# A change to a kernel

A Trainium2 kernel in raw Bass. Each change is traced through the code before it is run; then its result is given, and at the end why.

## The inputs

From the reference program:

~~~python
D_MODEL = 1024
BATCH = 1
SEQ = 512
DEPTH = 2
D_MIX = D_MODEL
D_FF = 4 * D_MODEL
NORM_EPS = 1e-5
SHORT_CONV = 4
ATT_HEAD_DIM = 64
ATT_Q_HEADS = (D_MIX // 2) // ATT_HEAD_DIM
ATT_KV_HEADS = ATT_Q_HEADS // 4
ATT_WINDOW = 128
ROPE_THETA = 500000.0
ROPE_DIM = ATT_HEAD_DIM // 4
ML_HEADS = 4
ML_V_DIM = (D_MIX // 2) // ML_HEADS
ML_QK_DIM = ML_V_DIM // 2
ML_CHUNK = 128
ML_NORM_EPS = 1e-6
SSM_HEAD_DIM = 64
SSM_HEADS = (D_MIX // 2) // SSM_HEAD_DIM
SSM_GROUPS = 2
SSM_STATE = 128
SSM_CHUNK = 128
RW_HEAD_DIM = 64
RW_HEADS = (D_MIX // 2) // RW_HEAD_DIM
RW_DECAY_LORA = 64
RW_AAA_LORA = 64
RW_GATE_LORA = 128
RW_LN_EPS = 64e-5
N_EVEN = (DEPTH + 1) // 2
N_ODD = DEPTH // 2
ATT_Q_W = ATT_Q_HEADS * ATT_HEAD_DIM
ATT_KV_W = ATT_KV_HEADS * ATT_HEAD_DIM
ML_QK_W = ML_HEADS * ML_QK_DIM
ML_V_W = ML_HEADS * ML_V_DIM
EVEN_IN = ATT_Q_W + 2 * ATT_KV_W + 2 * ML_QK_W + 2 * ML_V_W + 2 * ML_HEADS
EVEN_OUT = ATT_Q_W + ML_V_W
SSM_INNER = SSM_HEADS * SSM_HEAD_DIM
~~~

The reference program's inputs, by name, type and shape:

~~~text
x: float32 [1, 512, 1024]
mix_norm: float32 [2, 1024]
mlp_norm: float32 [2, 1024]
w_up: float32 [2, 1024, 4096]
w_down: float32 [2, 4096, 1024]
e_w_in: float32 [1, 1024, 2312]
e_w_out: float32 [1, 1024, 1024]
att_sinks: float32 [1, 8]
ml_conv_w: float32 [1, 4, 512]
ml_conv_b: float32 [1, 512]
ml_i_bias: float32 [1, 4]
ml_f_bias: float32 [1, 4]
ml_norm: float32 [1, 512]
o_w_in: float32 [1, 1024, 3336]
o_w_out: float32 [1, 1024, 1024]
ssm_conv_w: float32 [1, 4, 1024]
ssm_conv_b: float32 [1, 1024]
ssm_dt_bias: float32 [1, 8]
ssm_a_log: float32 [1, 8]
ssm_d: float32 [1, 8]
ssm_norm: float32 [1, 512]
rw_mu: float32 [1, 1792]
rw_w0: float32 [1, 512]
rw_w2: float32 [1, 64, 512]
rw_a0: float32 [1, 512]
rw_a2: float32 [1, 64, 512]
rw_g2: float32 [1, 128, 512]
rw_k_k: float32 [1, 512]
rw_k_a: float32 [1, 512]
rw_r_k: float32 [1, 8, 64]
rw_ln_w: float32 [1, 512]
rw_ln_b: float32 [1, 512]
final_norm: float32 [1024]
~~~

## The kernel

This version passes the check below. Parts that the changes do not touch are left out, as marked.

~~~python
from contextlib import ExitStack
import numpy as np
import concourse.bass as bass
from concourse import mybir
F32 = mybir.dt.float32
F32R = mybir.dt.float32r
ALU = mybir.AluOpType
ACT = mybir.ActivationFunctionType
AX = mybir.AxisListType
P = 128
T = 512
NT = T // P
D = 1024
KT = D // P
# ... lines 15 to 27 left out
def _const_columns():
# ... lines 29 to 39 left out
    dup = np.zeros((P, 2, P), np.float32)
    for g in range(2):
        for m in range(P):
            dup[64 * g + m % 64, g, m] = 1.0
    k = np.arange(2 * P)[None, :]
    band = np.where((k > _row) & (k <= _row + P), 0.0, NEG)
# ... lines 46 to 57 stand in the diff
    reset[:, ::P] = 0.0
    odd = [
        ("pairs", pairs),
        ("four", np.concatenate([_col < _row, _row < _col, _row <= _col, _row <= _col], 1)),
        ("reset", reset),
        ("heads", np.stack([_i // 64 == 0, _i // 64 == 1], 1)),
        ("to_head", np.concatenate([np.arange(8)[None, :] == 2 * f + _row // 64 for f in range(4)], 1)),
# ... lines 65 to 68 left out
    at, out = 0, {}
# ... lines 70 to 73 left out
MAIN_COLS, EVEN_COLS = _const_columns()
MAIN_AT, MAIN_W = _offsets(MAIN_COLS)
EVEN_AT, EVEN_W = _offsets(EVEN_COLS)
STACK_A = [("mix_norm", 16), ("mlp_norm", 16), ("final_norm", 8), ("ml_conv_w", 16), ("ml_conv_b", 4),
           ("ssm_conv_w", 32), ("ssm_conv_b", 8)]
STACK_B = [("rw_mu", 14), ("rw_w0", 4), ("rw_a0", 4), ("rw_k_k", 4), ("rw_k_a", 4), ("rw_r_k", 4)]
ROWS = [("att_sinks", 8), ("ml_i_bias", 4), ("ml_f_bias", 4), ("ssm_dt_bias", 8), ("ssm_a_log", 8), ("ssm_d", 8),
        ("ml_norm", 512), ("ssm_norm", 512), ("rw_ln_w", 512), ("rw_ln_b", 512)]
def _starts(spec):
    at, out = 0, {}
# ... lines 84 to 87 left out
A_AT, A_N = _starts(STACK_A)
B_AT, B_N = _starts(STACK_B)
# ... lines 90 to 96 left out
RW_ORDER = [12, 13] + list(range(4, 8)) + list(range(4)) + list(range(8, 12))
ODD_SLOTS = ([(O_DT, ("f", "dt"))] + [(O_XBC + P * j, ("xbc", j)) for j in range(8)]
             + [(O_Z + P * j, ("f", "z", j)) for j in range(4)] + [(O_RW + P * j, ("rw", j)) for j in RW_ORDER])
# ... lines 100 to 105 stand in the diff
            yield "soft", 0
        if j == 6:
            yield "cum", 0
            yield "rope", 4
# ... lines 110 to 145 left out
    after = {14: ("ssd_front", 0), 16: ("ssd_back", 0), 17: ("ssd_front", 1), 19: ("ssd_back", 1),
             20: ("ssd_front", 2), 22: ("ssd_back", 2), 23: ("ssd_front", 3), 25: ("ssd_back", 3)}
# ... lines 148 to 188 left out
STAGE_AT = 13056
ARENA = STAGE_AT + 2 * P
class Plan:
    def __init__(self):
        self.turns = [0] * NBANK
        self.at = {}
        self.next = 0
    def put(self, *key, bank=None, times=1):
        if bank is None:
            bank = self.next
            self.next = (self.next + 1) % NBANK
        assert key not in self.at, key
        self.at[key] = (bank, self.turns[bank])
        self.turns[bank] += times
def make_plan():
# ... lines 204 to 215 stand in the diff
                if kind == "slot":
# ... lines 217 to 224 stand in the diff
                elif kind == "att_turn":
                    put("turn", item[1], 0)
# ... lines 227 to 301 left out
def trunk(nc, dram, out):
    PLAN = make_plan()
    with ExitStack() as ctx:
        def sb(name, width):
            return ctx.enter_context(nc.sbuf_tensor(name, [P, width], F32))
        def sem(name):
            return ctx.enter_context(nc.semaphore(name))
        def cut(tile, at, *shape):
            n = int(np.prod(shape))
            v = tile[:, at:at + n]
            if len(shape) == 2:
                v = v.rearrange("p (a b) -> p a b", b=shape[1])
            if len(shape) == 3:
                v = v.rearrange("p (a b c) -> p a b c", b=shape[1], c=shape[2])
            return v
        ps = ctx.enter_context(nc.psum_tensor("ps", [P, NBANK, BANK], F32))
        h_t = sb("h", KT * T)
        y_t = sb("y_mix", KT * T)
# ... lines 320 to 324 left out
        main_t = sb("main", MAIN_W)
        cols_t = sb("cols", A_N + B_N)
# ... lines 327 to 329 left out
        with ExitStack() as inner:
            hn_hi = sbr(inner, "hn_hi", KT * T)[:, :].rearrange("p (k t) -> p k t", t=T)
            hn_lo = sbr(inner, "hn_lo", KT * T)[:, :].rearrange("p (k t) -> p k t", t=T)
# ... lines 333 to 337 left out
        rms_t = sb("rms", T)[:, :]
        relu_t = sb("relu", 2 * T)[:, :].rearrange("p (a t) -> p a t", a=2)
# ... lines 340 to 345 left out
        ident, ones, upper, blocks = const("ident"), const("ones"), const("upper"), const("blocks")
        eps = const("eps")
        def col_a(name, i):
            return cols_t[:, A_AT[name] + i:A_AT[name] + i + 1]
        def col_b(name, i):
            return cols_t[:, A_N + B_AT[name] + i:A_N + B_AT[name] + i + 1]
        def row(name, width):
            return rows_t[:, R_AT[name]:R_AT[name] + width]
        def over(ap, axis, n):
# ... lines 355 to 357 left out
            return v.to_broadcast(shape)
        def h8(ap):
            return ap.rearrange("p (c d) -> p c d", d=64)
        bank_full = [sem(f"bank_full{b}") for b in range(NBANK)]
        bank_free = [sem(f"bank_free{b}") for b in range(NBANK)]
# ... lines 363 to 369 stand in the diff
        stack_in = sem("stack_in")
        rows_in = sem("rows_in")
        lora_in = sem("lora_in")
        out_done = sem("out_done")
        dve_step = sem("dve_step")
        act_step = sem("act_step")
        stack_zero = sem("stack_zero")
        squared = sem("squared")
# ... lines 378 to 384 stand in the diff
            return ps[:, PLAN.at[key][0], :]
        def free(eng, *key):
            b, turn = PLAN.at[key]
            if turn:
                eng.wait_ge(bank_free[b], turn)
            return ps[:, b, :]
        def full(eng, *key):
            b, turn = PLAN.at[key]
            eng.wait_ge(bank_full[b], turn + 1)
            return ps[:, b, :]
        def drained(eng, *key):
            b, turn = PLAN.at[key]
            eng.wait_ge(bank_free[b], turn + 1)
        def full_sem(*key):
            return bank_full[PLAN.at[key][0]]
        def free_sem(*key):
            return bank_free[PLAN.at[key][0]]
        base = {}
        n_slots = 0
        for layer in range(2):
# ... lines 405 to 411 left out
        for layer in range(2):
# ... lines 413 to 425 left out
        even_t = take(EVEN_W)
        def even_const(name):
            at, w = EVEN_AT[name]
            return even_t[:, at:at + w]
        x_tok_in = rwkv_raw[:, 0:NT * D].rearrange("p (n d) -> p n d", n=NT)
# ... lines 431 to 433 left out
        f_tile = [cut(rwkv_raw, 2048, 2, T), cut(y_t, 3072, 2, T)]
        k_dup = take(2, P + T)
        v_dup = take(NT + 1, 2, P)
        conv_at = pos[0]
        conv_in = take(4, T + 3)
# ... lines 439 to 444 stand in the diff
        k_w = cut(arena, conv_at, NT, 256)
        w_ml = cut(late, 0, 4, 4, P)
        k_keep = cut(rwkv_raw, 0, 2, 512)
        dg = cut(arena, conv_at + 1024, 2, 4 * P)
        mtmp = cut(rwkv_raw, 3072, 2, 4 * P)
        qkw = cut(rwkv_raw, 2048, 2, 4 * P)
        n_sb = cut(rwkv_raw, 4096, 2, 2, 129 * 2)
# ... lines 452 to 454 left out
        def tiny(*shape):
            at = sm_at[0]
            sm_at[0] += int(np.prod(shape))
            assert sm_at[0] <= 640
            return cut(small, at, *shape)
        a_mx, a_nm, a_se, a_rs, a_es, a_l = (tiny(3, 4) for _ in range(6))
        fg, af, lf, li, gg, gmax, cmx, mx, marr, mm, dfa, dfb, wi_arg, em_arg = (tiny(NT, 4) for _ in range(14))
# ... lines 462 to 467 stand in the diff
        pos[0] = 0
        z_tok = take(NT, 512)
# ... lines 470 to 506 left out
        wa2 = lora[:, 0:512]
        g2 = lora[:, 512:1024]
# ... lines 509 to 526 left out
                 "kkraw inv_zero inv_filled omka_ready f_scaled x_out_right root_inverted sub_turned k_gained "
                 "kk_inverted tilde_kr o_gained y_ml_gated affine_made ml_normed affine_step").split()
        S = {n: sem(n) for n in names}
# ... lines 530 to 537 stand in the diff
                sp.dma_start(raw_w[:, n % RING], src).then_inc(w_full[n % RING], 16)
# ... lines 539 to 544 stand in the diff
                up = dram["w_up"][layer].rearrange("(k p) c -> p k c", p=P)
                down = dram["w_down"][layer].rearrange("(k p) c -> p k c", p=P)
                b0 = base["mlp", layer]
                with sp.Fori(0, 4) as i:
                    for s in range(16):
                        sp.wait_ge(w_cut, i * 16 + (b0 + s - RING + 1))
                        src = (up[:, :, bass.ds(i * (KT * SW) + s * SW, SW)] if s < 8 else
                               down[:, bass.ds(i * KT, KT), (s - 8) * SW:(s - 7) * SW])
                        sp.dma_start(raw_w[:, (b0 + s) % RING], src).then_inc(w_full[(b0 + s) % RING], 16)
            for t in range(NT):
                sp.wait_ge(S["x_out"], t + 1)
                sp.wait_ge(S["x_out_right"], t + 1)
                sp.dma_start(out[0, t * P:(t + 1) * P, :], arena[:, t * D:(t + 1) * D]).then_inc(out_done, 16)
            sp.wait_ge(out_done, 16 * NT)
        @block.gpsimd
        def _(pool):
# ... lines 561 to 563 left out
            for tile, spec, at in ((arena[:, STAGE_AT:STAGE_AT + P], STACK_A, A_AT),
                                   (arena[:, STAGE_AT + P:STAGE_AT + 2 * P], STACK_B, B_AT)):
                for name, n in spec:
                    a = dram[name]
                    axes = " ".join("abcd"[:len(a.shape)])
                    flat = a.rearrange(axes + " -> (" + axes + ")") if len(a.shape) > 1 else a
# ... lines 570 to 582 stand in the diff
            for layer in range(2):
                for n in range(base["in", layer], base["mlp", layer]):
                    pool.wait_ge(w_high, n + 1)
# ... lines 586 to 627 left out
        N_STACK = len(STACK_A) + len(STACK_B)
        stage_a, stage_b = arena[:, STAGE_AT:STAGE_AT + P], arena[:, STAGE_AT + P:STAGE_AT + 2 * P]
        @block.tensor
        def _(pe):
            mm = nc.tensor.matmul
            def close(ins, *key):
                ins.then_inc(full_sem(*key), 1)
            def turn(key, parts):
                o = free(pe, *key)
                for j, src in enumerate(parts):
                    ins = nc.tensor.transpose(o[:, j * P:(j + 1) * P], src, ident)
# ... lines 639 to 645 stand in the diff
                    o, (a_hi, a_lo), (b_hi, b_lo) = pairs(k)
                    mm(o, a_hi, b_hi, start=(k == 0), stop=False)
# ... lines 648 to 656 left out
            def operand_ready(phase):
                return lambda k: pe.wait_ge(normed, KT * phase + k + 1)
# ... lines 659 to 691 left out
            def even():
                dup = even_const("dup").rearrange("p (g m) -> p g m", g=2)
                turned = 0
                for item in even_front():
                    kind, u = item[0], item[1]
                    n, g = (u // 2, u % 2) if kind in ("score", "att_out") else (None, None)
                    if kind == "slot":
                        project_in(0, u)
# ... lines 700 to 705 stand in the diff
                        close(mm(free(pe, "rope", u), even_const("rot"), qk_raw[:, u, :], start=True, stop=True),
                              "rope", u)
                    elif kind == "dup":
                        pe.wait_ge(S["rope_done"], 1)
                        close(mm(free(pe, "dup", u), dup[:, u, :], k_rot, start=True, stop=True), "dup", u)
                    elif kind == "score":
                        if u == 0:
                            drained(pe, "dup", 1)
                            drained(pe, "dup", 0)
# ... lines 715 to 728 left out
                    elif kind == "att_out":
                        o = free(pe, "att", u)
                        for blk in range(2):
                            drained(pe, "turn", u, blk)
                            ins = mm(o, v_dup[:, n + blk, g, :], att_pt[:, u % 2, blk, :],
                                     start=(blk == 0), stop=(blk == 1))
# ... lines 735 to 740 stand in the diff
                        close(mm(o[:, 16:32], ones, lf_, start=True, stop=True), "cum", 0)
                    elif kind in ("g_row", "m_row"):
                        pe.wait_ge(S["g_diag" if kind == "g_row" else "m_diag"], u + 1)
                        close(mm(free(pe, kind, u), ones, dg[:, u % 2, :], start=True, stop=True), kind, u)
# ... lines 745 to 788 left out
            def odd():
# ... lines 790 to 887 left out
                for item in rwkv_chunks():
# ... lines 889 to 984 left out
                    else:
                        drained(pe, "rk_tok", n)
                        drained(pe, "rb_tok", n)
                        o = free(pe, "s_rw", n)
# ... lines 989 to 992 left out
                        close(ins, "s_rw", n)
                pe.wait_ge(S["y_rw_ready"], NT)
# ... lines 995 to 1015 stand in the diff
            close(ins, "norm", 4)
            pe.wait_ge(normed, KT * 7)
# ... lines 1018 to 1021 left out
        def _(act):
            steps = [0]
            A = nc.scalar.activation
            def link(ins):
                steps[0] += 1
                ins.then_inc(act_step, 1)
                act.wait_ge(act_step, steps[0])
            def drain(dst, *key, src=None, scale=1.0):
                o = full(act, *key)
                A(dst, o if src is None else src, ACT.Copy, scale=scale).then_inc(free_sem(*key), 1)
            next_slot = [0]
            def high_part(n):
                A(w_hi[:, n % CUT], raw_w[:, n % RING], ACT.Copy).then_inc(w_high, 1)
            def cut_next():
                n = next_slot[0]
                if n == n_slots:
                    return
                next_slot[0] += 1
                act.wait_ge(w_full[n % RING], 16 * (n // RING + 1))
                if n >= CUT:
                    b, turn = slot_use[n - CUT]
                    act.wait_ge(bank_full[b], turn + 1)
# ... lines 1044 to 1060 stand in the diff
                for f in range(4):
                    drain(y_mix[:, 4 + f, :], turned, f)
                for f in range(4):
                    drained(act, turned, f)
                    A(hid_hi[:, 4 + f, :], y_mix[:, 4 + f, :], ACT.Copy).then_inc(high, 1)
            def high_gained(gain, j):
                k = j % KT
                A(hn_hi[:, k, :], h[:, k, :], ACT.Copy, scale=col_a(gain, j)).then_inc(high, 1)
# ... lines 1069 to 1074 left out
            def mlp(layer):
                def hidden(i, j):
                    b, t0 = PLAN.at["mlp", layer, j]
                    act.wait_ge(bank_free[b], i * 2 + (t0 + 1))
                    A(relu_t[:, j % 2, :], relu_t[:, j % 2, :], ACT.Square).then_inc(hid_square, 1)
                    act.wait_ge(hid_square, i * 8 + (32 * layer + j + 1))
                    A(hid_hi[:, j, :], relu_t[:, j % 2, :], ACT.Copy).then_inc(hid_high, 1)
# ... lines 1082 to 1094 left out
                for s in range(16):
                    cut_next()
                    if s < 8:
                        hidden(3, s)
                    else:
                        b, t0 = PLAN.at["mlp", layer, s - 8]
                        act.wait_ge(bank_free[b], t0 + 8)
# ... lines 1102 to 1120 stand in the diff
            f_count = 0
            def drain_feature(layer, key, buf):
                drain(f_tile[layer][:, buf, :], *key)
            for item in even_front():
# ... lines 1125 to 1130 stand in the diff
                    elif key[0] == "qk":
                        drain(conv_in[:, key[1], 3:], *key)
                    else:
                        drain(qk_raw[:, key[1] if key[0] == "q" else 4, :], *key)
                    cut_next()
                    if u == 7:
# ... lines 1137 to 1142 stand in the diff
                        for g in range(2):
                            ins = A(v_dup[:, 1:NT + 1, g, 64 * j:64 * j + 64], o[:, :, g, :], ACT.Copy)
                    ins.then_inc(free_sem("v_att"), 1)
                elif kind == "turn" and u[0] == "v":
                    drain(v_ml[:, :, u[1], 0:P], *u, src=bank(u).rearrange("p (n d) -> p n d", n=NT))
                elif kind == "turn" and u[0] == "o":
                    drain(column_block(o_gate, u[1]), *u, src=bank(u).rearrange("p (n d) -> p n d", n=NT))
                elif kind == "dup":
                    act.wait_ge(S["halo"], 3)
                    drain(k_dup[:, u, P:], "dup", u)
                elif kind == "att_exp":
                    b = u % 3
                    act.wait_ge(S["att_max"], u + 1)
                    for j in range(4):
                        A(att_p[b][:, j, :], att_p[b][:, j, :], ACT.Exp, bias=a_nm[:, b, j:j + 1],
                          accum_out=a_rs[:, b, j:j + 1])
                    A(a_es[:, b, :], a_se[:, b, :], ACT.Exp).then_inc(S["att_exp"], 1)
                elif kind == "att_turn":
                    for blk in range(2):
                        drain(att_pt[:, u % 2, blk, :], "turn", u, blk)
                elif kind == "att_out":
# ... lines 1164 to 1169 left out
                    ins.then_inc(free_sem("att", u), 1)
                elif kind == "soft":
                    act.wait_ge(S["soft_e"], 1)
                    link(A(af, af, ACT.Exp, scale=-1.0))
                    A(af, af, ACT.Ln, bias=1.0).then_inc(S["soft_l"], 1)
# ... lines 1175 to 1184 left out
            for a in range(2):
                drain(k_keep[:, a, :], "k_tok", a)
            for j in range(4):
                drained(act, "o", j)
            A(o_gate, o_gate, ACT.Sigmoid).then_inc(S["o_sig"], 1)
            def ml_root(n):
                act.wait_ge(S["hm_done"], n + 1)
                A(mv[:, 4 * n:4 * n + 4, 1], mv[:, 4 * n:4 * n + 4, 1], ACT.Sqrt, bias=eps[:, 1:2]).then_inc(S["ln_root"], 1)
            for n in range(NT):
                for a in range(2):
                    if n >= 2:
                        act.wait_ge(S["hm_done"], n - 1)
                    drain(n_sb[:, n % 2, a, :], "num", n, a, src=bank(("num", n, a))[:, 0:258])
# ... lines 1198 to 1207 left out
            def ssm_squares(n):
                act.wait_ge(S["z_silu"], n + 1)
                for g in range(2):
                    link(A(z_tok[:, n, g * 256:(g + 1) * 256], s_y[:, n, g * 256:(g + 1) * 256], ACT.Square,
                           accum_out=gss[:, 2 * n + g:2 * n + g + 1]))
            f_count = 0
            for item in odd_front():
                kind = item[0]
                if kind == "slot":
# ... lines 1217 to 1220 left out
                    elif key[0] == "xbc":
                        drain(xbc_in[:, key[1], 3:], *key)
                    else:
                        drain(raw[:, key[1], 1:], *key)
# ... lines 1225 to 1233 left out
                elif kind == "turn" and item[1][0] == "z":
                    key = item[1]
                    o = full(act, *key).rearrange("p (n d) -> p n d", n=NT)
                    A(column_block(z_tok, key[1]), o, ACT.Silu).then_inc(free_sem(*key), 1)
                    if key[1] == 2:
                        act.wait_ge(rows_in, 16 * len(ROWS))
# ... lines 1240 to 1248 left out
                elif kind == "ssd_front":
# ... lines 1250 to 1255 left out
                    for half in range(2):
                        act.wait_ge(S["s_masked"], 2 * n + half + 1)
                        for j in range(4):
                            c = 8 * n + 4 * half + j
                            ins = A(s_w[:, half, j * P:(j + 1) * P], s_t[:, half, j * P:(j + 1) * P], ACT.Exp,
                                    bias=nacum[:, c:c + 1])
# ... lines 1262 to 1270 left out
            A(gss, gss, ACT.Sqrt, scale=1.0 / 256, bias=eps[:, 0:1]).then_inc(S["s_root"], 1)
            act.wait_ge(S["mixed"], 14)
            o = full(act, "kk_sum")
            A(rms_t[0:8, :], o[0:8, :], ACT.Sqrt).then_inc(free_sem("kk_sum"), 1)
            def ln_root(n):
                act.wait_ge(S["ln2_var"], n + 1)
                A(lnv[:, n, :], lnv[:, n, :], ACT.Sqrt, scale=1.0 / 64, bias=eps[:, 2:3]).then_inc(S["ln2_root"], 1)
            def sub_blocks(f, par):
                o = full(act, "sub", f, par).rearrange("p (n s) -> p n s", n=NT)
                for q in range(P // SUB):
                    rows = slice(q * SUB, (q + 1) * SUB)
                    ins = A(sub_tok[rows, :, 2 * f + par::8].rearrange("p s n -> p n s"), o[rows, :, rows], ACT.Copy,
                            scale=-1.0)
                ins.then_inc(free_sem("sub", f, par), 1)
            act.wait_ge(S["omka_ready"], 1)
            for f in range(4):
                o = full(act, "decay", f)
                A(decay_s[:, f, :], o, ACT.Sigmoid, bias=col_b("rw_w0", f)).then_inc(free_sem("decay", f), 1)
                o = full(act, "a", f)
                A(a_s[:, f, :], o, ACT.Sigmoid, bias=col_b("rw_a0", f)).then_inc(free_sem("a", f), 1)
# ... lines 1291 to 1293 left out
            for f in range(4):
# ... lines 1295 to 1300 left out
                A(cum_now[:, b, :], cum_now[:, b, :], ACT.Exp, scale=DECAY_K).then_inc(S["cum_exps"], 1)
                if f == 0:
                    for i in range(4):
                        drain(y_mix[:, i, :], "y_ssm", i)
                if f == 1:
                    for n in range(NT):
                        drain(g_tok[:, n, :], "g_tok", n)
                if f == 2:
                    sub_blocks(0, 0)
                    sub_blocks(0, 1)
                    for n in range(NT):
                        drain(v_tok[:, n, :], "rv_tok", n)
            A(e_s, e_a, ACT.Exp, scale=-DECAY_K).then_inc(S["scales"], 1)
# ... lines 1314 to 1317 left out
            def turned(n):
                if n >= 2:
                    full(act, "s_rw", n - 2)
                drain(k_tok[:, n % 2, :], "rk_tok", n)
                drain(bb_tok[:, n % 2, :], "rb_tok", n)
# ... lines 1323 to 1331 left out
            for n in range(NT):
                fill_inverses(n)
                for half in range(2):
                    hs = slice(4 * half, 4 * half + 4)
                    o = full(act, "pt", n, 1, half)[0:HALF, :].rearrange("p (a t) -> p a t", a=4)
                    A(inv_q[0:HALF, hs, :], o[:, :, HALF:], ACT.Copy).then_inc(free_sem("pt", n, 1, half), 1)
                for half in range(2):
                    hs = slice(4 * half, 4 * half + 4)
                    o = full(act, "dt_", n, 1, half)[0:HALF, 0:4 * HALF].rearrange("p (a t) -> p a t", a=4)
                    A(inv_t[0:HALF, hs, HALF:], o, ACT.Copy, scale=-1.0).then_inc(free_sem("dt_", n, 1, half), 1)
                drain(rhs_sb, "rhs", n)
# ... lines 1343 to 1348 left out
                drain(neg_u, "u", n, scale=-1.0)
                drain(y_rw[:, n, :], "y", n)
# ... lines 1351 to 1358 left out
            A(token_root, o[:, 0:NT], ACT.Sqrt, scale=1.0 / D, bias=eps[:, 0:1]).then_inc(free_sem("norm", 4), 1)
            act.wait_ge(S["root_inverted"], 1)
            for t in range(NT):
                o = full(act, "result", t, 0)
                A(arena[:, t * D:t * D + 512], o, ACT.Copy, scale=token_root[:, t:t + 1]).then_inc(S["x_out"], 1)
        @block.vector
        def _(dve):
            steps = [0]
            V = nc.vector
            def link(ins):
                steps[0] += 1
# ... lines 1370 to 1376 stand in the diff
                    V.tensor_tensor(rms_t, rms_t, relu_t[:, k % 2, :], ALU.add).then_inc(summed, 1)
                else:
                    V.tensor_copy(rms_t, relu_t[:, k % 2, :]).then_inc(summed, 1)
# ... lines 1380 to 1405 stand in the diff
                        full(dve, "y_rw", f)
                for k in range(KT):
                    dve.wait_ge(high, KT * (3 * layer + 1) + k + 1)
                    V.tensor_tensor(hid_lo[:, k, :], y_mix[:, k, :], hid_hi[:, k, :].bitcast(F32), ALU.subtract
                                    ).then_inc(normed, 1)
            def low_gained(phase, gain, j):
                k = j % KT
                dve.wait_ge(high, KT * phase + k + 1)
                V.scalar_tensor_tensor(out=hn_lo[:, k, :], in0=h[:, k, :], scalar=col_a(gain, j),
                                       in1=hn_hi[:, k, :].bitcast(F32), op0=ALU.mult, op1=ALU.subtract
                                       ).then_inc(normed, 1)
            def project_out(layer):
                low_mixed(layer)
                for k in range(KT):
                    o = full(dve, "out", layer, k)
                    V.tensor_tensor(h[:, k, :], h[:, k, :], o, ALU.add).then_inc(free_sem("out", layer, k), 1)
# ... lines 1422 to 1426 left out
            def mlp(layer):
                def hidden(i):
                    for j in range(8):
                        b, t0 = PLAN.at["mlp", layer, j]
                        dve.wait_ge(bank_full[b], i * 2 + (t0 + 1))
                        V.scalar_tensor_tensor(out=relu_t[:, j % 2, :], in0=ps[:, b, :], scalar=0.0, in1=rms_t,
                                               op0=ALU.max, op1=ALU.mult).then_inc(bank_free[b], 1)
                        dve.wait_ge(hid_high, i * 8 + (32 * layer + j + 1))
                        V.tensor_tensor(hid_lo[:, j, :], relu_t[:, j % 2, :], hid_hi[:, j, :].bitcast(F32), ALU.subtract
                                        ).then_inc(hid_ready, 1)
                        dve.wait_ge(hid_ready, i * 8 + (32 * layer + j + 1))
                def add(i, j):
# ... lines 1439 to 1445 stand in the diff
                        low_gained(3, "mix_norm", 8 + j)
                    else:
                        V.tensor_scalar(y_mix[:, j, :], h[:, j, :], col_a("final_norm", j), None, ALU.mult
                                        ).then_inc(normed, 1)
# ... lines 1450 to 1459 left out
            def conv(dst, src, w, b, i, tiles, signal):
                link(V.tensor_scalar(dst, src[:, 0:T], col_a(w, i), col_a(b, i), ALU.mult, ALU.add))
                for tap in range(1, 4):
                    ins = V.scalar_tensor_tensor(out=dst, in0=src[:, tap:tap + T], scalar=col_a(w, tap * tiles + i),
                                                 in1=dst, op0=ALU.mult, op1=ALU.add)
                    if tap < 3:
# ... lines 1466 to 1475 stand in the diff
            V.memset(v_ml[:, :, :, 128:129], 1.0).then_inc(S["v_ones"], 1)
            dve.wait_ge(rows_in, 16 * len(ROWS))
            g_ps = full(dve, "gates").rearrange("p (n c) -> p n c", n=NT)[:, :, P - 8:]
            link(V.tensor_tensor(li, g_ps[:, :, 0:4], over(row("ml_i_bias", 4), 1, NT), ALU.add))
            V.tensor_tensor(fg, g_ps[:, :, 4:8], over(row("ml_f_bias", 4), 1, NT), ALU.add).then_inc(free_sem("gates"), 1)
# ... lines 1481 to 1491 left out
            V.tensor_copy(cumb, o[:, 0:32].rearrange("p (a b) -> p a b", a=2)).then_inc(free_sem("cum", 0), 1)
# ... lines 1493 to 1502 left out
            def gate_maxima(n):
                o = full(dve, "g_row", n).rearrange("p (a t) -> p a t", a=4)
                link(V.tensor_reduce(gmax[:, n, :], o, AX.X, ALU.max))
                V.tensor_tensor(mtmp[:, n % 2, :].rearrange("p (a t) -> p a t", a=4), o, over(const("add_ts"), 1, 4),
                                ALU.add).then_inc(free_sem("g_row", n), 1)
# ... lines 1508 to 1527 left out
            def weight_exponents(n):
# ... lines 1529 to 1531 left out
                V.tensor_tensor(mtmp[:, n % 2, :].rearrange("p (a t) -> p a t", a=4), over(const("add_st"), 1, 4), o,
                                ALU.subtract).then_inc(free_sem("m_row", n), 1)
                drained(dve, "m_row", n)
                dve.sem_inc(S["wl_ready"], 1)
                if n + 2 < NT:
                    diag(dg[:, n % 2, :], mm_[:, n + 2, :], S["m_diag"])
            dve.wait_ge(even_in, 16)
            cos, sin = even_const("cos"), even_const("sin")
            for i in (4, 0, 1, 2, 3):
# ... lines 1541 to 1543 left out
                V.tensor_tensor(relu_t[:, i % 2, :], o, sin, ALU.mult).then_inc(free_sem("rope", i), 1)
                link(V.tensor_tensor(dst, qk_raw[:, i, :], cos, ALU.mult))
                drained(dve, "rope", i)
                V.tensor_tensor(dst, dst, relu_t[:, i % 2, :], ALU.add).then_inc(S["rope_done"], 1)
            sinks = row("att_sinks", 8)
            band, first = even_const("band"), even_const("first")
            def att_scores(u):
# ... lines 1551 to 1557 left out
                for par in range(2):
                    o = full(dve, "score", u, par).rearrange("p (a k) -> p a k", a=2)
                    V.scalar_tensor_tensor(out=att_p[b][:, 2 * par:2 * par + 2, :], in0=o, scalar=0.125,
                                           in1=over(band if n else first, 1, 2), op0=ALU.mult, op1=ALU.add
                                           ).then_inc(free_sem("score", u, par), 1)
# ... lines 1563 to 1974 left out
def kernel(**inputs):
# ... lines 1976 to 1978 left out
    arrays, dram = {}, {}
# ... lines 1980 to 1983 left out
    for name, a in data.items():
        arrays[f"in_{name}"] = a
        dram[name] = nc.dram_tensor(f"in_{name}", a.shape, mybir.dt.from_np(a.dtype), kind="ExternalInput").ap()
# ... lines 1987 to 1990 left out
~~~

## The check

Each version is built for the chip and then run in the instruction-level simulator with its race detector on. The run must end, and the outputs must be finite and agree with the reference within bounds. A version can fail by a data race, a semaphore race, a deadlock, NaN or inf, wrong values, a read of memory that it has not written, or a refusal by the build. The simulator fills memory that was never written with NaN and refuses most reads of bytes that still belong to an earlier tile. The race detector takes semaphore waits and drains, with what follows from them, as order. Queue order serves between TensorE's matmuls and transposes, except in the row-tile case below; on another engine it does not order a compute instruction's write after an earlier compute instruction's read, whatever the distance. It also counts as data races, when nothing orders them, two engines on one PSUM bank and 32-partition quadrant, reads included; two matmuls from different row tiles of one tiling mode into one bank and quadrant; and two Pool instructions in which different Q7 cores both read or both write the same 16 partitions, the cores being counted from each operand's start partition. A wait on an engine's compute instruction covers its earlier compute instructions. Most reads of SBUF or PSUM bytes last written under another tensor's name are refused, padding included.

## Change 1, to the kernel above

~~~diff
--- before.py
+++ after.py
@@ -46,12 +46,13 @@
     first = np.where((k > _row) & (k <= _row + P) & (k >= P), 0.0, NEG)
     even = [("cos", cos), ("sin", sin), ("rot", rot), ("dup", dup.reshape(P, -1)), ("band", band), ("first", first)]
     common = [
-        ("ident", np.eye(P)), ("ones", np.ones((P, P))),
+        ("ident", np.eye(P)),
+        ("eps", np.repeat(np.array([[1e-5, 1e-6, 64e-5, 0.0]]), P, 0)),
+        ("ones", np.ones((P, P))),
         ("upper", _row <= _col),
         ("blocks", (_row // 64) == (_col // 64)),
         ("add_st", np.where(_row <= _col, 0.0, NEG)),
         ("add_ts", np.where(_col <= _row, 0.0, NEG)),
-        ("eps", np.repeat(np.array([[1e-5, 1e-6, 64e-5, 0.0]]), P, 0)),
     ]
     pairs = (((_col // SUB) % 2 == 1) & ((_row // SUB) == (_col // SUB) - 1))[:, (_i // SUB) % 2 == 1]
     reset = np.ones((P, T))
@@ -100,6 +101,10 @@
 def even_front():
     for j in range(11):
         yield "slot", j
+        if j == 0:
+            for k in range(KT):
+                yield "x", k
+            yield "stacks", 0
         if j == 1:
             yield "turn", ("gates",)
         if j == 4:
@@ -204,12 +209,10 @@
     plan = Plan()
     put = plan.put
     for k in range(KT):
-        put("x", k)
+        put("hn", k)
     for layer in range(2):
-        put("norm", 2 * layer)
-        if layer == 0:
-            put("stack_a")
-            put("stack_b")
+        if layer:
+            put("norm", 2 * layer)
         if layer == 0:
             for item in even_front():
                 kind = item[0]
@@ -217,8 +220,11 @@
                     put(*EVEN_SLOTS[item[1]][1])
                 elif kind == "turn":
                     put(*item[1])
-                elif kind in ("rope", "dup"):
+                elif kind in ("rope", "dup", "x"):
                     put(*item)
+                elif kind == "stacks":
+                    put("stack_a")
+                    put("stack_b")
                 elif kind == "score":
                     put("score", item[1], 0)
                     put("score", item[1], 1)
@@ -363,7 +369,10 @@
         w_full = [sem(f"w_full{r}") for r in range(RING)]
         w_high = sem("w_high")
         w_cut = sem("w_cut")
-        x_in = sem("x_in")
+        x_in = [sem(f"x_in{n}") for n in range(NT)]
+        gain_in = sem("gain_in")
+        x_root = sem("x_root")
+        x_normed = sem("x_normed")
         ident_in = sem("ident_in")
         main_in = sem("main_in")
         even_in = sem("even_in")
@@ -378,7 +387,6 @@
         rms_root = sem("rms_root")
         normed = sem("normed")
         summed = sem("summed")
-        scaled = sem("scaled")
         high = sem("high")
         hid_square, hid_high, hid_ready = sem("hid_square"), sem("hid_high"), sem("hid_ready")
         def bank(key):
@@ -439,6 +447,8 @@
         conv_out = take(4, T)
         v_ml = take(NT, 4, 129)
         o_gate = take(NT, 512)
+        gain_row = o_gate.rearrange("p n d -> p (n d)")[:, 0:D]
+        hn_tok = cut(y_t, 0, NT, D)
         att_p = [cut(rwkv_raw, 0, 4, 256), cut(rwkv_raw, 1024, 4, 256),
                  relu_t.rearrange("p a t -> p (a t)").rearrange("p (j k) -> p j k", k=256)]
         att_pt = y_mix[:, 4:, :].rearrange("p (a b) t -> p a b t", a=2)
@@ -462,6 +472,7 @@
         cumb = tiny(2, 16)
         wgt_arg = tiny(NT, 4)
         dn = tiny(2, 4)
+        x_rms = tiny(NT)
         st6 = tiny(4, 6)
         mv = tiny(16, 2)
         raw = cut(rwkv_raw, 0, 14, T + 1)
@@ -530,8 +541,21 @@
         block = ctx.enter_context(nc.Block())
         @block.sync
         def _(sp):
-            sp.dma_start(x_tok_in, dram["x"][0].rearrange("(n p) d -> p n d", p=P)).then_inc(x_in, 16)
-            sp.dma_start(main_t[:, 0:2 * P], dram["main_const"][:, 0:2 * P]).then_inc(ident_in, 16)
+            first = MAIN_AT["ones"][0]
+            sp.dma_start(main_t[:, 0:first], dram["main_const"][:, 0:first]).then_inc(ident_in, 16)
+            sp.dma_start(gain_row, dram["mix_norm"][0:1, :].to_broadcast([P, D])).then_inc(gain_in, 16)
+            def load_x(n):
+                sp.dma_start(x_tok_in[:, n, :], dram["x"][0, n * P:(n + 1) * P, :]).then_inc(x_in[n], 16)
+            def load_constants():
+                sp.dma_start(main_t[:, first:], dram["main_const"][:, first:]).then_inc(main_in, 16)
+                sp.dma_start(even_t, dram["even_const"]).then_inc(even_in, 16)
+                for name, n in ROWS:
+                    sp.dma_start(row(name, n), dram[name][0:1, :].to_broadcast([P, n])).then_inc(rows_in, 16)
+                sp.dma_start(wa2[0:64, :], dram["rw_w2"][0]).then_inc(lora_in, 16)
+                sp.dma_start(wa2[64:128, :], dram["rw_a2"][0]).then_inc(lora_in, 16)
+                sp.dma_start(g2, dram["rw_g2"][0]).then_inc(lora_in, 16)
+            load_x(0)
+            load_x(1)
             def load(n, src):
                 if n >= RING:
                     sp.wait_ge(w_cut, n - RING + 1)
@@ -539,6 +563,11 @@
             for layer in range(2):
                 for j, (c0, _) in enumerate(EVEN_SLOTS if layer == 0 else ODD_SLOTS):
                     load(base["in", layer] + j, w_in[layer][:, c0:c0 + SW].rearrange("(k p) c -> p k c", p=P))
+                    if layer == 0 and j == 0:
+                        load_x(2)
+                        load_x(3)
+                    if layer == 0 and j == 1:
+                        load_constants()
                 for j in range(KT):
                     load(base["out", layer] + j,
                          w_out[layer][:, j * SW:(j + 1) * SW].rearrange("(k p) c -> p k c", p=P))
@@ -570,13 +599,6 @@
                     pool.dma_start(tile[at[name]:at[name] + n, :], flat.rearrange("(n p) -> n p", p=P)
                                    ).then_inc(stack_in, 16)
                     n_stack += 1
-            pool.dma_start(main_t[:, 2 * P:], dram["main_const"][:, 2 * P:]).then_inc(main_in, 16)
-            pool.dma_start(even_t, dram["even_const"]).then_inc(even_in, 16)
-            for name, n in ROWS:
-                pool.dma_start(row(name, n), dram[name][0:1, :].to_broadcast([P, n])).then_inc(rows_in, 16)
-            pool.dma_start(wa2[0:64, :], dram["rw_w2"][0]).then_inc(lora_in, 16)
-            pool.dma_start(wa2[64:128, :], dram["rw_a2"][0]).then_inc(lora_in, 16)
-            pool.dma_start(g2, dram["rw_g2"][0]).then_inc(lora_in, 16)
             def low_part(n):
                 nc.gpsimd.tensor_tensor(w_lo[:, n % CUT], raw_w[:, n % RING], w_hi[:, n % CUT].bitcast(F32), ALU.subtract
                                         ).then_inc(w_cut, 1)
@@ -639,7 +661,7 @@
                 close(ins, *key)
             def norm(i):
                 o = free(pe, "norm", i)
-                pe.wait_ge(summed, KT * (i + 1))
+                pe.wait_ge(summed, KT * i)
                 close(mm(o, ones, rms_t, start=True, stop=True), "norm", i)
             def products(pairs):
                 for k in range(KT):
@@ -700,6 +722,12 @@
                     elif kind == "turn":
                         turn_projected(0, u, turned % 2)
                         turned += 1
+                    elif kind == "x":
+                        turn(("x", u), [x_tok_in[:, t, u * P:(u + 1) * P] for t in range(NT)])
+                    elif kind == "stacks":
+                        pe.wait_ge(stack_in, 16 * N_STACK)
+                        for key, tile in (("stack_a", stage_a), ("stack_b", stage_b)):
+                            close(nc.tensor.transpose(free(pe, key)[:, 0:P], tile, ident), key)
                     elif kind == "rope":
                         drained(pe, *(("q", u) if u < 4 else ("k",)))
                         pe.wait_ge(even_in, 16)
@@ -735,6 +763,7 @@
                         close(ins, "att", u)
                     elif kind == "cum":
                         pe.wait_ge(S["lf_ready"], 1)
+                        pe.wait_ge(main_in, 16)
                         o = free(pe, "cum", 0)
                         lf_ = lf.rearrange("p a b -> p (a b)")
                         mm(o[:, 0:16], upper, lf_, start=True, stop=True)
@@ -995,21 +1024,21 @@
                 for f in range(4):
                     turn(("y_rw", f), [y_rw[:, n, f * P:(f + 1) * P] for n in range(NT)])
             pe.wait_ge(ident_in, 16)
-            pe.wait_ge(x_in, 16)
-            for k in range(KT):
-                turn(("x", k), [x_tok_in[:, n, k * P:(k + 1) * P] for n in range(NT)])
+            for n in range(NT):
+                pe.wait_ge(x_normed, n + 1)
+                for k in range(KT):
+                    ins = nc.tensor.transpose(bank(("hn", k))[:, n * P:(n + 1) * P], hn_tok[:, n, k * P:(k + 1) * P],
+                                              ident)
+                    if n == NT - 1:
+                        close(ins, "hn", k)
             for layer in range(2):
-                norm(2 * layer)
-                if layer == 0:
-                    pe.wait_ge(stack_in, 16 * N_STACK)
-                    for key, tile in (("stack_a", stage_a), ("stack_b", stage_b)):
-                        close(nc.tensor.transpose(free(pe, key)[:, 0:P], tile, ident), key)
-                    pe.wait_ge(main_in, 16)
+                if layer:
+                    norm(2 * layer)
                 (even if layer == 0 else odd)()
                 project_out(layer)
                 norm(2 * layer + 1)
                 mlp(layer)
-            pe.wait_ge(summed, KT * 5)
+            pe.wait_ge(summed, KT * 4)
             o = free(pe, "norm", 4)
             for t in range(NT):
                 ins = mm(o[:, t:t + 1], rms_t[:, t * P:(t + 1) * P], ones[:, 0:1], start=True, stop=True)
@@ -1044,17 +1073,17 @@
                     act.wait_ge(w_cut, n - CUT + 1)
                 high_part(n)
             def square(i, k):
-                n = KT * i + k
+                n = KT * (i - 1) + k
                 if k >= 2:
                     act.wait_ge(summed, n - 1)
                 A(relu_t[:, k % 2, :], h[:, k, :], ACT.Square).then_inc(squared, 1)
             def norm(i):
                 o = full(act, "norm", i)
                 A(rms_t, o, ACT.Sqrt, scale=1.0 / D, bias=eps[:, 0:1]).then_inc(free_sem("norm", i), 1)
-            def cut_normed():
-                for k in range(KT):
-                    act.wait_ge(scaled, k + 1)
-                    A(hn_hi[:, k, :], relu_t[:, k % 2, :], ACT.Copy).then_inc(high, 1)
+            def token_root_mean(n):
+                act.wait_ge(x_in[n], 16)
+                link(A(h_t[:, n * D:(n + 1) * D], x_tok_in[:, n, :], ACT.Square, accum_out=x_rms[:, n:n + 1]))
+                A(x_rms[:, n:n + 1], x_rms[:, n:n + 1], ACT.Sqrt, scale=1.0 / D, bias=eps[:, 0:1]).then_inc(x_root, 1)
             def cut_mixed(turned):
                 for k in range(4):
                     A(hid_hi[:, k, :], y_mix[:, k, :], ACT.Copy).then_inc(high, 1)
@@ -1102,19 +1131,17 @@
                         square(2 * layer + 2, s - 8)
                         if layer == 0:
                             high_gained("mix_norm", 8 + s - 8)
+            act.wait_ge(ident_in, 16)
+            token_root_mean(0)
+            token_root_mean(1)
+            cut_next()
+            token_root_mean(2)
+            token_root_mean(3)
             for k in range(KT):
-                drain(h[:, k, :], "x", k)
-            cut_next()
-            cut_next()
-            for k in range(KT):
-                drained(act, "x", k)
-                square(0, k)
-            act.wait_ge(main_in, 16)
-            norm(0)
-            for key, at, n in (("stack_a", 0, A_N), ("stack_b", A_N, B_N)):
-                o = full(act, key)
-                A(cols_t[:, at:at + n], o[:, 0:n], ACT.Copy).then_inc(free_sem(key), 1)
-            cut_normed()
+                o = full(act, "hn", k)
+                A(hn_hi[:, k, :], o, ACT.Copy).then_inc(high, 1)
+                if k == 3:
+                    cut_next()
             def column_block(tile, j):
                 return tile[:, :, j * P:(j + 1) * P]
             turned = 0
@@ -1125,6 +1152,11 @@
                 kind, u = item
                 if kind == "slot":
                     key = EVEN_SLOTS[u][1]
+                    if u == 0:
+                        for k in range(KT):
+                            if k % 2 == 0:
+                                drain(h[:, k, :], "x", k)
+                        full(act, "x", KT - 1)
                     if key[0] == "f":
                         drain_feature(0, key, f_count % 2)
                         f_count += 1
@@ -1137,6 +1169,10 @@
                         for i in range(4):
                             act.wait_ge(S["conv_ready"], i + 1)
                             A(conv_out[:, i, :], conv_out[:, i, :], ACT.Silu).then_inc(S["silu_done"], 1)
+                elif kind == "stacks":
+                    for key, at, n in (("stack_a", 0, A_N), ("stack_b", A_N, B_N)):
+                        o = full(act, key)
+                        A(cols_t[:, at:at + n], o[:, 0:n], ACT.Copy).then_inc(free_sem(key), 1)
                 elif kind == "turn" and u[0] == "v_att":
                     o = full(act, "v_att").rearrange("p (n g d) -> p n g d", n=NT, g=2)
                     for j in range(2):
@@ -1370,7 +1406,7 @@
                 ins.then_inc(dve_step, 1)
                 dve.wait_ge(dve_step, steps[0])
             def sum_squares(i, k):
-                n = KT * i + k
+                n = KT * (i - 1) + k
                 dve.wait_ge(squared, n + 1)
                 if k:
                     dve.wait_ge(summed, n)
@@ -1380,26 +1416,6 @@
             def norm(i):
                 drained(dve, "norm", i)
                 link(V.reciprocal(rms_t, rms_t))
-                if i == 0:
-                    drained(dve, "stack_a")
-                    drained(dve, "stack_b")
-                    dve.wait_ge(main_in, 16)
-                if i:
-                    return
-                for k in range(KT):
-                    if k >= 2:
-                        low(i, k - 2)
-                    V.scalar_tensor_tensor(out=relu_t[:, k % 2, :], in0=h[:, k, :], scalar=col_a("mix_norm", k),
-                                           in1=rms_t, op0=ALU.mult, op1=ALU.mult
-                                           ).then_inc(scaled, 1)
-                low(i, KT - 2)
-                low(i, KT - 1)
-            def low(i, k):
-                phase = [0, 2, 3, 5][i]
-                dve.wait_ge(high, KT * phase + k + 1)
-                V.tensor_tensor(hn_lo[:, k, :], relu_t[:, k % 2, :], hn_hi[:, k, :].bitcast(F32), ALU.subtract
-                                ).then_inc(normed, 1)
-                dve.wait_ge(normed, KT * phase + k + 1)
             def low_mixed(layer):
                 if layer == 1:
                     for f in range(4):
@@ -1439,7 +1455,7 @@
                     b, t0 = PLAN.at["mlp", layer, j]
                     dve.wait_ge(bank_full[b], i * 2 + (t0 + 2))
                     V.tensor_tensor(h[:, j, :], h[:, j, :], ps[:, b, :], ALU.add).then_inc(bank_free[b], 1)
-                dve.wait_ge(summed, KT * (2 * layer + 2))
+                dve.wait_ge(summed, KT * (2 * layer + 1))
                 def final(j):
                     sum_squares(2 * layer + 2, j)
                     if layer == 0:
@@ -1466,10 +1482,24 @@
                         link(ins)
                     else:
                         ins.then_inc(signal, 1)
-            drained(dve, "x", KT - 1)
+            dve.wait_ge(gain_in, 16)
+            for n in range(NT):
+                dve.wait_ge(x_root, n + 1)
+                link(V.reciprocal(x_rms[:, n:n + 1], x_rms[:, n:n + 1]))
+                V.scalar_tensor_tensor(out=hn_tok[:, n, :], in0=x_tok_in[:, n, :], scalar=x_rms[:, n:n + 1], in1=gain_row,
+                                       op0=ALU.mult, op1=ALU.mult).then_inc(x_normed, 1)
             for k in range(KT):
-                sum_squares(0, k)
-            norm(0)
+                o = full(dve, "hn", k)
+                dve.wait_ge(high, k + 1)
+                V.tensor_tensor(hn_lo[:, k, :], o, hn_hi[:, k, :].bitcast(F32), ALU.subtract).then_inc(normed, 1)
+                dve.wait_ge(normed, k + 1)
+                dve.sem_inc(free_sem("hn", k), 1)
+            for k in range(1, KT, 2):
+                o = full(dve, "x", k)
+                V.tensor_copy(h[:, k, :], o).then_inc(free_sem("x", k), 1)
+            drained(dve, "stack_a")
+            drained(dve, "stack_b")
+            dve.wait_ge(main_in, 16)
             V.memset(k_dup[:, :, 0:P], 0.0).then_inc(S["halo"], 1)
             V.memset(v_dup[:, 0, :, :], 0.0).then_inc(S["halo"], 1)
             V.memset(conv_in[:, :, 0:3], 0.0).then_inc(S["halo"], 1)
~~~

### Trace

1. Hunks in order.
- Constants: `eps` moves between `ident` and `ones` in `main_t`.
- `even_front`: after slot 0 it yields `x` 0..7, then `stacks`.
- Plan: `hn` 0..7 are put first, `norm` 0 is dropped, and `x` and the stacks are put inside the even front.
- Semaphores: `x_in` becomes a list of four; `gain_in`, `x_root` and `x_normed` are new; `scaled` goes.
- Buffers: `gain_row` lies on `o_gate`, `hn_tok` on `y_t`, and `x_rms` is a tiny of 4.
- SP: split x loads, the gain row, and the constants moved from the Pool queue.
- PE: `norm` count shifted by KT, `x`/`stacks` branches, a `main_in` wait at `cum`, per-token-block transposes into the `hn` banks, final `summed` at KT * 4.
- ACT: `square` index shifted, `token_root_mean`, `hn_hi` copies, and at slot 0 the even x drains followed by `full(act, "x", KT - 1)`; a stacks branch.
- DVE: `sum_squares` index shifted, the old norm 0 body removed, token normalisation, `hn_lo`, odd x copies, stack waits.

2. Constants. `ident` is 128 wide and `eps` 4, so `first` = 132. The first DMA brings columns 0..131, and ACT waits `ident_in` 16 before the first `Sqrt` with `eps[:, 0:1]`. PE reads `ones` at norm 1 and at `cum`; `cum` has its own `main_in` wait, and norm 1 comes later on the same queue. Closed.

3. Does `gain_row` meet the staging columns? The printed takes add up as follows: `even_t` 512+512+128+256+256+256 = 1920; `k_dup` 1280 gives 3200; `v_dup` 1280 gives 4480; `conv_in` 2060 gives 6540; `conv_out` 2048 gives 8588; `v_ml` 2064 gives 10652; `o_gate` 2048 gives 12700. `gain_row` covers 10652..11675 and staging starts at 13056, so they are disjoint. The DVE waits `gain_in` 16 before reading. ACT first writes `o_gate` at the `o` turns, long after.

4. Token statistics. For n=0, ACT waits `x_in[0]` 16, squares into `h_t[:, 0:1024]` with its sum in `x_rms[:, 0:1]`, and links; then `Sqrt` increments `x_root` to 1. The DVE waits 1, takes the reciprocal with a link, and writes `hn_tok[:, 0, :]`, incrementing `x_normed` to 1. For n=3 the count is 4 on both. `h_t` holds 8 * 512 = 4096 columns = 4 * 1024, so the scratch fits. The root over D with 1e-5 matches the old norm. Both DVE inputs begin at partition 0. The link guards the same-engine read after write, which the Trainium skill (VectorE: DVE Perf Modes) says the DRAIN after every DVE op does not.

5. The `hn` banks. `free` is not called, but these are turn 0 uses. PE writes columns n*P..n*P+127 of each bank and closes only at n=3, setting `bank_full[k]` = 1. ACT waits 1 and copies to `hn_hi`, `high` = k+1. The DVE waits `full` and `high` k+1 before it reads, so the two readers never share the bank at one time. Its `sem_inc` comes after `dve.wait_ge(normed, k + 1)`, so `bank_free[k]` = 1 marks a finished read. These transposes do not accumulate and each writes its own columns, so four pieces per bank keep their data. Ordered.

6. Shifted counts. `square(1, k)` uses n = k, waits `summed` n-1 and increments `squared`; PE `norm(1)` waits `summed` 8; after mlp 0 `norm(2)` waits 16; the last waits KT * 4 = 32. Norms 1 to 4 give four groups of 8. mlp's wait KT * (2*layer+1) is 8 and 24, the counts before its own sums. `high` and `normed` still have 8 in phase 0. Consistent.

7. Now the bank plan for the first slot and the x turns. NBANK is not printed, but PSUM has 8 banks of 2 KiB, each holding 512 fp32, and `ps` is `[P, NBANK, BANK]`; eight `hn` groups held together need NBANK = 8. The `hn` puts leave `next` = 0 and turns all 1. Then `put(*EVEN_SLOTS[0][1])` takes bank 0, turn 1. `x` 0 takes bank 1 turn 1, `x` 3 bank 4 turn 1, `x` 6 bank 7 turn 1, and `x` 7 bank 0 turn 2.

8. PE side. It runs `project_in(0, 0)` into bank 0, then `turn(("x", u), ...)` for u=0..7. `turn` starts with `o = free(pe, *key)`. For u=0 this waits `bank_free[1]` >= 1, which DVE gives. For u=6 it waits `bank_free[7]` >= 1, also given. For u=7 it waits `bank_free[0]` >= 2. Increment one comes from `hn` 0. Increment two must come from the drain of slot 0.

9. Who drains slot 0? ACT, in the slot branch: at u=0 it drains `x` 0, 2, 4, 6, then calls `full(act, "x", KT - 1)`, and only afterwards reaches `drain_feature` or one of the other `drain(...)` calls for the slot's key. `full` on `x` 7 waits `bank_full[0]` >= 3: `hn` 0 gives 1, slot 0 gives 2, and the third is the close of `turn(("x", 7))`. PE cannot issue that before ACT's drain, and ACT cannot issue the drain before it.

10. Could another engine raise `bank_free[0]` meanwhile? The DVE, after its eight `hn` increments, frees only `x` 1, 3, 5, whose banks are 2, 4 and 6, then stops at `full(dve, "x", 7)`. Its `x` 7 release would itself follow the transpose. Pool and SP never touch bank semaphores in the printed lines. Could the wait be an over-count? No: `full` waits turn + 1 = 3, exact. With a smaller NBANK the slot's bank would be met by an earlier x, with the same cycle.

11. The purpose of that wait is real in part: `f_tile[0]` is `rwkv_raw` from 2048, inside `x_tok_in` (0..4095), so slot 0's drain must follow the transposes that read the columns it writes. The wait on `x` 7 is wider than that, while bank reuse demands slot 0's drain before the transposes of `x` 7.

12. Remaining places. The even `h` columns written by ACT are covered for the DVE by `drained(dve, "stack_a")`, later on the ACT queue. The odd ones follow `x_root`, which covers the scratch squares. The bodies of `project_in` and `cut_next`'s slot_use, and RING, are partly left out. SP's early loads need `w_cut` progress only after RING slots and do not bear on the cycle. No race was found ahead of it.

13. Weighing: the PE–ACT cycle over bank 0 stands on every schedule. PE waits `bank_free[0]` >= 2 at `x` 7 while ACT waits `bank_full[0]` >= 3 before draining slot 0. It is met early, before any output is written. The forecast is a deadlock.

Verdict before the run: it deadlocks (chance of passing: 4 in 100).

### Result

The version deadlocked.

~~~text
DeadlockException: Deadlock detected!
simulate(): machine quiescent with 26 timeline(s) still parked — deadlock:
  core 0 I-510: parked on SemWait { wait: SyncWait { sync_type: semaphore, id: 120, ant_name: Some("w_high"), wait_mode: sem_ge_imm, wait_value: Some(3), wait_reg: None }, receive_overhead_ns: 35 }
  core 0 I-5166: parked on SemWait { wait: SyncWait { sync_type: semaphore, id: 100, ant_name: Some("bank_full0"), wait_mode: sem_ge_imm, wait_value: Some(3), wait_reg: None }, receive_overhead_ns: 4 }
  core 0 I-6864: parked on SemWait { wait: SyncWait { sync_type: semaphore, id: 100, ant_name: Some("bank_full0"), wait_mode: sem_ge_imm, wait_value: Some(3), wait_reg: None }, receive_overhead_ns: 7 }
[cut]
~~~

## Trying a fix

Step 9 found it: the two printed `bank_full0` waits for 3 are those of ACT and the DVE on `x` 7; Pool's `w_high` wait for 3 likely follows from ACT's stall, and the rest is cut. `x` 7 needs a bank freed before slot 0 drains.

~~~diff
--- before.py
+++ after.py
@@ -221,6 +221,8 @@
                 elif kind == "turn":
                     put(*item[1])
-                elif kind in ("rope", "dup", "x"):
+                elif kind in ("rope", "dup"):
                     put(*item)
+                elif kind == "x":
+                    put(*item, bank=1 + item[1] % (NBANK - 1) if item[1] else None)
                 elif kind == "stacks":
                     put("stack_a")
~~~

`x` 7 moves to bank 1, turn 2, so PE needs only `hn` 1 and ACT's drain of `x` 0, which precedes ACT's wait. The stacks take banks 2 and 3, and slot 1 starts at bank 4, as in the kernel before the change, so later bank choices likely stay as tested. The printed waits order each reuse. A second fault hidden in left-out lines remains the main risk. Chance of passing: 77 in 100.

The patched version passed the check.

The pass confirms that this placement frees `x` 7 and that the rest of the change runs without another fault. It cures the cycle by a bank choice, with no wait added and nothing of the change given up; `x` 7 now reuses the bank of `x` 0. The rotation kept for slot 1 was not tested apart from the move, and its benefit rests on left-out puts. The patched version was not run on a chip.

## Why change 1 failed

The deciding rule comes from the code: `free` waits for `turn` drains and `full` for `turn + 1` closes, so a group cannot share a bank with an older one whose drain waits for it. Before the change, ScalarE drained all eight `x` groups ahead of its first slot. A chip would hang too (not run): the Trainium skill's "Debugging Trainium Hangs" names unsatisfiable semaphore waits as a cause.

The trace in hindsight. The forecast was right. Steps 7 and 8 placed slot 0 and `x` 7 in one bank, and step 9 closed the cycle; these deciding steps hold. The wait of PE for `bank_free[0]` is not among the printed messages and is read from the code. Step 7 inferred NBANK = 8, which the run bears out. Step 3 rests on the left-out starting position of `take` and the unprinted widths of `cos`, `sin` and `rot`. Step 11 assumes that slot 0 drains to `f_tile`, while the contents of `EVEN_SLOTS` are not printed. The deadlock tests steps 6 and 12 only in part; the pass of the patched version supports their shifted counts and orders.

To carry over. When a change adds a wait for a bank group ahead of an older group's drain, work out the rotating bank of each and check that neither the awaited group nor any group issued before it on its queue needs the bank which that delayed drain releases.
